# A change to a kernel

A Trainium2 kernel in raw Bass. Each change is traced through the code before it is run; then its result is given, and at the end why.

## The inputs

From the reference program:

~~~python
D_MODEL = 2048
BATCH = 1
SEQ = 256
DEPTH = 1
CTX_LEN = 256
GRID_W = 64
CHUNK = 128
EPS = 1e-6
ADA_CHUNKS = 6
R_HEADS = 8
R_DK = 64
R_DV = 128
R_QK = R_HEADS * R_DK
R_WIDTH = R_HEADS * R_DV
ROPE_BASE = 10000.0
M_HEADS = 4
M_DK = 128
M_DV = 256
M_QK = M_HEADS * M_DK
M_WIDTH = M_HEADS * M_DV
M_CONV = 3
M_N_GATES = 2 * 2 * M_HEADS
P_HEADS = 8
P_NKEYS = 128
P_EXPERTS = P_NKEYS * P_NKEYS
P_DQ = 256
P_TOPK = 16
P_BLOCK = 128
IN_SPLITS = (R_QK, R_QK, R_WIDTH, R_WIDTH, M_QK, M_QK, M_WIDTH, M_WIDTH, M_N_GATES, D_MODEL, D_MODEL)
IN_COLS = 2 * R_QK + 2 * R_WIDTH + 2 * M_QK + 2 * M_WIDTH + M_N_GATES + 2 * D_MODEL
N_MEM = 256
NEG = -1e30
POOL_WINDOWS = (2, 4, 8, 16)
POOL_GROUPS = 4
POOL_GW = D_MODEL // 8
POOL_W = POOL_GROUPS * POOL_GW
SWA_CONFIGS = ((128, 1), (512, 4), (2048, 16))
SWA_GROUPS = 3
SWA_HPG = 4
SWA_HEADS = SWA_GROUPS * SWA_HPG
HEAD_DIM = 128
SWA_QKV = SWA_HEADS * HEAD_DIM
SWA_OUT = SWA_HPG * HEAD_DIM
BLK = 128
GLA_HEADS = 4
def setup_inputs(seed=0):
    out = dict(first_inputs(seed))
    for name, value in second_inputs(seed + 1).items():
        if name != "x":
            out[name + "_2"] = value
    return out
def setup_inputs(seed=0):
    import zlib
    import numpy as np
    out = dict(_drawn_inputs(seed))
    spreads = {}
    factors = {}
    for name, (base, spread) in spreads.items():
        noise = np.random.default_rng([zlib.crc32(name.encode()), seed]).standard_normal(out[name].shape)
        drawn = base * np.exp(spread * noise) if base else spread * noise
        out[name] = jnp.asarray(drawn.astype(out[name].dtype))
    for name, factor in factors.items():
        out[name] = (out[name] * factor).astype(out[name].dtype)
    return out
~~~

## The kernel

This version passes the check below. Parts that the changes do not touch are left out, as marked.

~~~python
from contextlib import ExitStack
import numpy as np
import concourse.bass as bass
from concourse import mybir
F32 = mybir.dt.float32
F32R = mybir.dt.float32r
U32 = mybir.dt.uint32
ALU = mybir.AluOpType
ACT = mybir.ActivationFunctionType
AX = mybir.AxisListType.X
ds = bass.ds
P = 128
T = 256
TB = T // P
D = 2048
KB = D // P
CG = 512
EPS = 1e-6
SLOTS = 4
# ... lines 20 to 25 left out
PEER_H, PEER_K, PEER_TOP = 8, 128, 16
HP = 2 * PEER_H
# ... lines 28 to 41 left out
        self.eng, self.sem, self.n, self.moved = eng, sem, 0, 0
# ... lines 43 to 55 left out
    def sem(name):
        held.append(nc.alloc_semaphore(name=name))
        return held[-1]
# ... lines 59 to 140 left out
def phase_modulation(nc, e):
    ring, ps = e.ring, e.ps
    with ExitStack() as ctx:
        sb = lambda name, shape: ctx.enter_context(nc.sbuf_tensor(name, shape, F32))
        sem = phase_semaphores(nc, ctx)
# ... lines 146 to 172 left out
        def _(act):
# ... lines 174 to 180 left out
            act.dma_start(e.ident[:], io["k_ident"]).then_inc(rows_in, 16)
# ... lines 182 to 200 left out
        def _(dve):
# ... lines 202 to 211 left out
            dve.tensor_reduce(part_sum[:], e.ident[:].rearrange("p (j c) -> p c j", c=TILE_M)[:, 0:2], AX, ALU.add).then_inc(part_ready, 1)
# ... lines 213 to 215 left out
            for c in range(ADA1):
                if c == X_FROM - 1:
                    dve.wait_ge(squares, 4)
                    dve.tensor_scalar(rstd[:], ss[:], 1.0 / D, EPS, ALU.mult, ALU.add).then_inc(var_ready, 1)
# ... lines 220 to 232 left out
        def _(pe):
# ... lines 234 to 236 left out
            pe.transpose(ps[:, 6, 0:92], rows_b[:], e.ident[0:92, 0:92]).then_inc(rows_turned, 1)
            pe.transpose(ps[:, 7, 0:P], rows_a[:], e.ident[:]).then_inc(rows_turned, 1)
# ... lines 239 to 269 left out
def phase_projection(nc, e):
    ring, ps, io = e.ring, e.ps, e.io
    with ExitStack() as ctx:
        sem = phase_semaphores(nc, ctx)
        sb = lambda name, shape, dt=F32: ctx.enter_context(nc.sbuf_tensor(name, shape, dt))
# ... lines 275 to 316 left out
        def _(sp):
            sp.dma_start(cond_bias[:], by_row(io["b_ada"][0, 2 * D:6 * D])).then_inc(cond_bias_in, 16)
# ... lines 319 to 331 left out
            sp.dma_start(by_row(e.mod_rows[0]), cond_rows).then_inc(cond_stored, 16)
            sp.wait_ge(cond_stored, 16)
        @block.scalar
        def _(act):
            act.dma_start(e.gate_bias[:], io["m_gate_bias"][0].rearrange("a b c -> (a b c)").partition_broadcast(P)).then_inc(e.gate_bias_in, 16)
# ... lines 337 to 497 left out
def load_tiles(sp, ring, sources, turn, skip=0):
# ... lines 499 to 527 left out
def gemm_split(pe, ring, split, pieces, m, lhs, banks, wait_free, tb_done):
    n = len(pieces) * TILE_K
    for t, (slot, turn) in enumerate(pieces):
        for h in range(2):
# ... lines 532 to 536 left out
            for tb, out in enumerate(banks):
# ... lines 538 to 547 left out
                elif t == len(pieces) - 1 and h == 1:
# ... lines 549 to 568 left out
def phase_first_block(nc, e):
    ring, ps, io, lat, cxt = e.ring, e.ps, e.io, e.lat, e.cxt
    with ExitStack() as ctx:
        sem = phase_semaphores(nc, ctx)
        sb = lambda name, shape, dt=F32: ctx.enter_context(nc.sbuf_tensor(name, shape, dt))
# ... lines 574 to 580 left out
        N_COLS, N_OUT = len(COLS), D // CG
# ... lines 582 to 588 left out
        GROUPS = N_COLS + 3 * N_OUT
        def group_of(m):
            c, t = divmod(m, SLOTS)
# ... lines 592 to 597 left out
        X, Y, V, U = 4, 5, 6, 7
# ... lines 599 to 639 left out
        h2 = e.h2 = nc.alloc_sbuf_tensor_at("h2_tokens", [P, TB, D], F32, offset=mix_at)
        e.h2_at = mix_at
        early_keys, early_shift = (lambda j: cxt[:, j, 0:HP // 2 * P]), (lambda j: lat[:, j, RK:RK + D // 2])
# ... lines 643 to 688 left out
        def _(sp):
            sp.dma_start(rz, io["ret_decay"][0].rearrange("a h -> (a h)").partition_broadcast(P)).then_inc(tables, 16)
# ... lines 691 to 695 left out
            for c in range(1, N + 1):
# ... lines 697 to 701 left out
                if c == M_GATED // SLOTS + 2:
                    sp.wait_ge(y_ready, 1)
                    for n in range(N_OUT):
                        sp.dma_start(gt1(n), e.mod_rows[0, n * CG:(n + 1) * CG].partition_broadcast(P)).then_inc(late_in, 16)
                        sp.dma_start(x_again(n), tokens_of(io["x"][0])[:, :, n * CG:(n + 1) * CG]).then_inc(late_in, 16)
                if c == W0 + 1:
                    sp.wait_ge(m_turned, FILLS)
                    for n in range(N_OUT):
                        cols = slice(n * CG, (n + 1) * CG)
                        sp.dma_start(scale2(n), e.mod_rows[0, 2 * D:3 * D][cols].partition_broadcast(P)).then_inc(early_in, 16)
                        sp.dma_start(g2(n), io["norm2_g"][0, cols].partition_broadcast(P)).then_inc(early_in, 16)
                    for j in range(2):
                        sp.dma_start(early_keys(j), io["peer_keys"][0].rearrange("h a k d -> k (h a) d")[:, j * HP // 2:(j + 1) * HP // 2]).then_inc(early_in, 16)
                        sp.dma_start(early_shift(j), e.mod_rows[0, D + j * D // 2:D + (j + 1) * D // 2].partition_broadcast(P)).then_inc(early_in, 16)
# ... lines 716 to 720 left out
        def _(pe):
# ... lines 722 to 728 left out
            def dense(m):
                c, t = divmod(m, SLOTS)
# ... lines 731 to 736 left out
                for h, tb in ((0, 0), (1, 0), (0, 1), (1, 1)) if last else ((0, 0), (0, 1), (1, 0), (1, 1)):
# ... lines 738 to 740 left out
                    elif tb == 0:
# ... lines 742 to 757 left out
                    elif last and h == 1:
# ... lines 759 to 766 left out
            def turn_qk(f):
# ... lines 768 to 776 left out
                for a in range(2):
                    for tb in range(TB):
                        j = 2 * (f % 4) + a
                        src = rotated[:, tb, j * P:(j + 1) * P] if f < 4 else lat[:, tb, MO + j * P:MO + (j + 1) * P]
                        tr = pe.transpose(ps[:, turn_bank[f], a * T + tb * P:a * T + (tb + 1) * P], src, e.ident[:])
# ... lines 782 to 814 left out
            def turn_u():
                pe.wait_ge(u_ready, 1)
                pe.wait_ge(y_out, R_HEADS)
                for j in range(J):
                    tr = pe.transpose(ps[0:R, U, j * P:(j + 1) * P], us[:, j], e.ident[:])
                tr.then_inc(u_turned, 1)
            def turn_max():
                pe.wait_ge(max_ready, 1)
                for d in range(2):
                    for tb in range(TB):
                        at = 64 + (d * TB + tb) * R
                        tr = pe.transpose(ps[:, V, at:at + R], M[:, d, tb * P:(tb + 1) * P], e.ident[0:R, 0:R])
                tr.then_inc(max_turned, 1)
            def conv_turn(i):
# ... lines 829 to 833 left out
                for tb in range(TB):
                    at = i % PER_SLOT % 2 * T + tb * P
                    tr = pe.transpose(ps[:, X + i % PER_SLOT // 2, at:at + P], src[:, tb, col:col + P], e.ident[:])
# ... lines 837 to 869 left out
            def turn_y(f):
# ... lines 871 to 874 left out
                for a in range(2):
                    for tb in range(TB):
                        k = 2 * f + a
                        tr = pe.transpose(ps[:, fill_bank(f), a * T + tb * P:a * T + (tb + 1) * P], lat[:, tb, y_cols(k):y_cols(k) + P], e.ident[:])
                tr.then_inc(y_turned, 1)
            def turn_merged(f):
# ... lines 881 to 883 left out
                for a in range(2):
                    for tb in range(TB):
                        tr = pe.transpose(ps[:, fill_bank(f), a * T + tb * P:a * T + (tb + 1) * P],
                                          gate_r(f // 2)[:, tb, (f % 2 * 2 + a) * P:(f % 2 * 2 + a + 1) * P], e.ident[:])
# ... lines 888 to 925 left out
        def _(act):
# ... lines 927 to 1013 left out
            act.activation(ps[:, 6, 0:1], e.ident[:, 0:1], ACT.Sqrt)
            token_squares(N_OUT - 1)
        @block.vector
        def _(dve):
# ... lines 1018 to 1048 left out
            def weigh_ret(h):
                dve.wait_ge(dexp_ready, h + 1)
                for s in range(TB):
                    on = dti[:, h % 2, s, s * P:(s + 1) * P]
                    x = dve.tensor_tensor(on, on, e.ident[:], ALU.add)
# ... lines 1054 to 1274 left out
def rms_stats_on_vector(dve, step, count, ss, rstd, squares, var_ready, root_ready):
    dve.wait_ge(squares, count)
    dve.tensor_scalar(rstd, ss, 1.0 / D, EPS, ALU.mult, ALU.add).then_inc(var_ready, 1)
# ... lines 1278 to 1285 left out
def phase_peer(nc, e):
    ring, ps, io, TOP = e.ring, e.ps, e.io, PEER_TOP
    with ExitStack() as ctx:
        sem = phase_semaphores(nc, ctx)
# ... lines 1290 to 1301 stand in the diff
        assert next_place(nc) == e.h2_at
        sb("h2_place", [P, TB, D])
        h2, qT = e.h2, sb("peer_q_T", [P, 2, T])
        diag = sb("pick_diagonal", [P, 3, P])
        ss, rstd = sb("ss2", [P, TB]), sb("rstd2", [P, TB])
        top_now, top_at = sb("key_top", [P, 2, TOP]), sb("key_top_at", [P, 2, TOP], U32)
        top_key = sb("key_top_number", [P, 2, TOP])
        left = sb("scores_left", [P, T])
        pairs = sb("pair_scores", [P, TOP, TOP])
        best, best_at = sb("pair_top", [P, TOP]), sb("pair_top_at", [P, TOP], U32)
        half, half_f = sb("pair_half", [P, 2, R_PICKS], U32), sb("pair_half_f", [P, 2, R_PICKS])
        hot, key_of = sb("pair_one_hot", [P, R_PICKS, TOP]), sb("picked_key", [P, 2, R_PICKS])
# ... lines 1314 to 1316 left out
        sums, parts = sb("x2_sums", [P, 2, TB]), sb("x2_part_sums", [P, 2, KB // 4])
        var, inverse, unused = sb("x2_var", [P, 2, TB]), sb("x2_inverse", [P, TB]), sb("unused_root", [P, 1])
        pre_rstd = sb("pre_rstd", [P, TB])
        mem_ss, mem_rstd = sb("mem_ss", [P, TB]), sb("mem_rstd", [P, TB])
# ... lines 1321 to 1326 stand in the diff
        FILLS_X = KB // 4
        part = lambda ap, f: ap[:, f * CG:(f + 1) * CG]
        up_sum = ps[:, 4:8].rearrange("p b n -> p (b n)")
        square_out = ps[:, 0:4].rearrange("p b n -> p (b n)")
        var_ready, root_ready = sem("var2_ready"), sem("root2_ready")
        h2_ready, turned, turned_out = sem("h2_ready"), sem("h2_turned"), sem("h2_turned_out")
        q_done, q_out, s_done, s_out = sem("q_done"), sem("q_out"), sem("s_done"), sem("s_out")
        lists_read, shifted, exp_done = sem("lists_read"), sem("softmax_shifted"), sem("softmax_exp")
        picks_ready, weights_ready, go = sem("picks_ready"), sem("weights_ready"), sem("gather_go")
        down_landed = [sem(f"down_landed{s}") for s in range(ROWS)]
# ... lines 1337 to 1342 stand in the diff
        mem_in, mem_squares, mem_var, mem_root = sem("mem_in"), sem("mem_squares"), sem("mem_var"), sem("mem_root")
        mem_inverse, mem_normed, mem_turned, mem_turned_out = sem("mem_inverse"), sem("mem_normed"), sem("mem_turned"), sem("mem_turned_out")
        kv_tb_done, kv_out = sem("kv_tb_done"), sem("kv_out")
        KEY_FILLS, H_FILLS = HP // 4, KB // 4
        KEYS_TURNED, FILLS = KEY_FILLS + H_FILLS, KEY_FILLS + TB * H_FILLS
        TAIL = PER_TB
# ... lines 1349 to 1374 stand in the diff
            sp.dma_start(e.x_rows[:, 1], e.x[:, 1]).then_inc(e.x_kept, 16)
            sp.wait_ge(e.x_kept, 16 * TB)
        @block.gpsimd
        def _(pool):
            for G in range(GROUPS):
                if G % PER_ROUTE == 0:
                    pool.wait_ge(picks_ready, G // PER_ROUTE + 1)
# ... lines 1382 to 1394 left out
                                            bass.IndirectOffsetOnAxis(ap=expert[:, p:p + 1], axis=0)).then_inc(up_landed[p % ROWS], 16)
            for f in range(FILLS_X):
                pool.wait_ge(x2_ready, 1 + f + 1)
# ... lines 1398 to 1410 stand in the diff
                        k = s * TILE_K + kk
# ... lines 1412 to 1419 stand in the diff
                if u >= 2:
                    pe.wait_ge(s_out, u - 1)
                for tb in tbs:
                    mm = pe.matmul(ps[:, 2 + u % 2, tb * P:(tb + 1) * P], qT[:, u % 2, tb * P:(tb + 1) * P], keysT[:, i], start=True, stop=True)
                mm.then_inc(s_done, 1)
            def turn_keys(n, f):
                if n >= 2:
                    pe.wait_ge(turned_out, n - 1)
                for a in range(4):
                    tr = pe.transpose(ps[:, 4 + n % 2, a * P:(a + 1) * P], keys(4 * f + a), e.ident[:])
                tr.then_inc(turned, 1)
            def turn_h2(n, tb, g):
                pe.wait_ge(h2_ready, tb * H_FILLS + g + 1)
                if n >= 2:
                    pe.wait_ge(turned_out, n - 1)
                for a in range(4):
                    tr = pe.transpose(ps[:, 4 + n % 2, a * P:(a + 1) * P], h2[:, tb, (4 * g + a) * P:(4 * g + a + 1) * P], e.ident[:])
                tr.then_inc(turned, 1)
            def turn_xn(tb, f):
# ... lines 1439 to 1442 left out
                for a in range(4):
                    tr = pe.transpose(ps[:, fill % 2, a * P:(a + 1) * P], xn[tb][:, (4 * f + a) * P:(4 * f + a + 1) * P], e.ident[:])
                tr.then_inc(xn_turned, 1)
            turn_keys(0, 0)
# ... lines 1447 to 1467 stand in the diff
                q = p - 1 if G == GROUPS - 1 else p
                pe.wait_ge(up_landed[q % ROWS], in_turn(q))
                if G == PER_TB:
                    pe.wait_ge(sum_taken, 1)
                if G == GROUPS - 1:
# ... lines 1473 to 1476 left out
                for b in range(4):
                    mm = pe.matmul(ps[:, 4 + b], diag[:, G % 2], up[:, p % ROWS, b * CG:(b + 1) * CG],
                                   start=(G % PER_TB == 0), stop=(G % PER_TB == PER_TB - 1), skip_group_check=True)
                    if G == GROUPS - 1:
# ... lines 1481 to 1490 stand in the diff
                    if f >= 2:
                        pe.wait_ge(mem_turned_out, f - 1)
                    for a in range(2):
                        for tb in range(TB):
                            tr = pe.transpose(ps[:, f % 2, (a * TB + tb) * P:(a * TB + tb + 1) * P], mem[tb][:, (2 * f + a) * P:(2 * f + a + 1) * P], e.ident[:])
                    tr.then_inc(mem_turned, 1)
                if 0 <= G - KV < KV_PIECES:
                    n, s, tb = (G - KV) // (SLOTS * TB), (G - KV) // TB % SLOTS, (G - KV) % TB
                    if G == KV:
# ... lines 1500 to 1508 left out
                    elif s == SLOTS - 1:
                        mm.then_inc(kv_tb_done, 1)
                if 0 <= G - (XN + 1) < FILLS_X:
                    if G == XN + 1:
                        pe.wait_ge(kv_out, N_KV * TB)
                    turn_xn(0, G - (XN + 1))
# ... lines 1515 to 1517 left out
        def _(act):
            step = e.act_step
            def copy_query(u):
                i, tbs = UNITS[u]
                if i % NB < NB - 1:
                    act.wait_ge(q_done, q_count(u))
                else:
                    act.wait_ge(ring.used, used_after((i // NB + 1) * SLOTS, base))
                if u >= 2:
                    act.wait_ge(s_done, u - 1)
                cols = slice(tbs[0] * P, (tbs[-1] + 1) * P)
                act.activation(qT[:, u % 2, cols], ps[:, u % 2, cols], ACT.Copy).then_inc(q_out, 1)
            def copy_score(u):
                i, tbs = UNITS[u]
                act.wait_ge(s_done, u + 1)
                cols = slice(tbs[0] * P, (tbs[-1] + 1) * P)
                act.activation(scores[:, i].rearrange("p b k -> p (b k)")[:, cols], ps[:, 2 + u % 2, cols], ACT.Copy).then_inc(s_out, 1)
# ... lines 1535 to 1541 left out
            def softmax_exp(r):
                w = weight[:, r * R_PICKS:(r + 1) * R_PICKS]
                act.wait_ge(shifted, r + 1)
                act.activation(w, w, ACT.Exp).then_inc(exp_done, 1)
# ... lines 1546 to 1548 left out
                act.activation(e.hT_hi[:, 4 * f:4 * f + 4, tb * P:(tb + 1) * P], ps[:, fill % 2].rearrange("p (a t) -> p a t", a=4),
                               ACT.Copy).then_inc(hi_out, 1)
            act.wait_ge(var_ready, 1)
            act.activation(rstd[:], rstd[:], ACT.Sqrt).then_inc(root_ready, 1)
# ... lines 1553 to 1562 stand in the diff
            for g in range(H_FILLS):
                copy_h2(KEYS_TURNED + g, 1, g)
            for u in range(2, 4):
# ... lines 1566 to 1573 stand in the diff
                step(act.activation(gelu[:, first:first + 2], dots[:, first:first + 2], ACT.Gelu))
                if G % PER_ROUTE == 0:
                    act.wait_ge(weights_ready, G // PER_ROUTE + 1)
                act.activation(share[:, first:first + 1], gelu[:, first:first + 1], ACT.Copy, scale=weight[:, first:first + 1]).then_inc(share_ready, 1)
                if G == GROUPS - 1:
                    act.wait_ge(share_ready, G + 1)
                    act.activation(diag[:, 2], e.ident[:], ACT.Copy, scale=share[:, first:first + 1]).then_inc(diag_ready, 1)
                step(act.activation(share[:, first + 1:first + 2], gelu[:, first + 1:first + 2], ACT.Copy, scale=weight[:, first + 1:first + 2]))
# ... lines 1582 to 1608 stand in the diff
                if G == MEM_SCALE - 2:
                    act.wait_ge(mem_var, 1)
                    act.activation(mem_rstd[:], mem_rstd[:], ACT.Sqrt).then_inc(mem_root, 1)
                if 0 <= G - MEM_SCALE < TB:
# ... lines 1613 to 1620 left out
                for n in range(N_KV):
                    if G == KV + (n + 1) * SLOTS * TB + 1:
                        act.wait_ge(kv_tb_done, n + 1)
                        act.wait_ge(ring.used, used_after((N + n + 1) * SLOTS, base))
                        for tb in range(TB):
                            act.activation(e.kv[:, tb, n * CG:(n + 1) * CG], ps[:, 2 * n + tb], ACT.Copy).then_inc(kv_out, 1)
                if 0 <= G - (XN + 2) < FILLS_X:
                    copy_hi(0, G - (XN + 2))
            act.activation(unused[:], e.ident[:, 0:1], ACT.Sqrt)
            for f in range(FILLS_X):
                act.wait_ge(x2_ready, 1 + f + 1)
                act.activation(part(down[:, 1], f), part(acc[:], f), ACT.Square, accum_out=parts[:, 0, f:f + 1]).then_inc(x2_squared, 1)
                if f:
                    act.wait_ge(xf_ready, 1 + f)
                    act.activation(part(down[:, 2], f - 1), part(e.x[:, 1], f - 1), ACT.Square, accum_out=parts[:, 1, f - 1:f]).then_inc(xf_squared, 1)
            act.wait_ge(xf_ready, 1 + FILLS_X)
            act.activation(part(down[:, 2], FILLS_X - 1), part(e.x[:, 1], FILLS_X - 1), ACT.Square, accum_out=parts[:, 1, FILLS_X - 1:]).then_inc(xf_squared, 1)
# ... lines 1638 to 1642 left out
        def _(dve):
            step = e.dve_step
            def key_list(r, a):
                tb, h = divmod(r, PEER_H)
                i = 2 * h + a
                dve.wait_ge(s_out, unit_of(i, tb) + 1)
                top16(dve, step, scores[:, i, tb], left[:, 0:PEER_K], top_now[:, a], top_at[:, a])
                if a == 1:
                    dve.sem_inc(lists_read, 1)
            def pair_list(r):
                wide = [P, TOP, TOP]
                step(dve.tensor_tensor(pairs[:], top_now[:, 0].unsqueeze(2).to_broadcast(wide), top_now[:, 1].unsqueeze(1).to_broadcast(wide), ALU.add))
                top16(dve, step, pairs[:].rearrange("p i j -> p (i j)"), left[:], best, best_at)
                dve.tensor_tensor(weight[:, r * R_PICKS:(r + 1) * R_PICKS], best[:], best[:, 0:1].to_broadcast([P, TOP]), ALU.subtract).then_inc(shifted, 1)
            def pick_numbers(r):
                wide = [P, R_PICKS, TOP]
                step(dve.tensor_copy(top_key[:], top_at[:]))
                step(dve.tensor_scalar(half[:, 0], best_at[:], 4, None, ALU.logical_shift_right))
                step(dve.tensor_scalar(half[:, 1], best_at[:], TOP - 1, None, ALU.bitwise_and))
# ... lines 1662 to 1674 left out
            def add_even(G):
# ... lines 1676 to 1678 left out
                if G % PER_TB == 0:
                    if G:
                        dve.wait_ge(x2_ready, 1)
                    dve.tensor_scalar(acc[:], up[:, p % ROWS], share[:, p:p + 1], None, ALU.mult).then_inc(even_added, 1)
                else:
                    dve.wait_ge(even_added, G)
                    dve.scalar_tensor_tensor(acc[:], up[:, p % ROWS], share[:, p:p + 1], acc[:], ALU.mult, ALU.add).then_inc(even_added, 1)
            def variance_x2(tb):
                step(dve.tensor_scalar(var[:, 0, tb:tb + 1], sums[:, 0, tb:tb + 1], 1.0 / D, EPS, ALU.mult, ALU.add))
                step(dve.reciprocal(inverse[:, tb:tb + 1], var[:, 0, tb:tb + 1]))
            def variance_xf(tb):
                step(dve.scalar_tensor_tensor(var[:, 1, tb:tb + 1], sums[:, 1, tb:tb + 1], 1.0 / D, inverse[:, tb:tb + 1], ALU.mult, ALU.mult))
# ... lines 1691 to 1695 left out
            def copy_lo(tb, f):
                fill = tb * FILLS_X + f
                dve.wait_ge(hi_out, fill + 1)
                if f == 0:
                    dve.wait_ge(e.x_kept, 16 * (tb + 1))
# ... lines 1701 to 1703 left out
            dve.tensor_scalar(rstd[:], ss[:], 1.0 / D, EPS, ALU.mult, ALU.add).then_inc(var_ready, 1)
            dve.wait_ge(root_ready, 1)
            step(dve.reciprocal(rstd[:], rstd[:]))
            for tb in range(TB):
                for f in range(H_FILLS):
                    dve.scalar_tensor_tensor(part(h2[:, tb], f), part(h2[:, tb], f), rstd[:, tb:tb + 1], shift2(f), ALU.mult, ALU.add).then_inc(h2_ready, 1)
            dve.wait_ge(h2_ready, TB * H_FILLS)
            for a in range(2):
                key_list(0, a)
            pair_list(0)
            pick_numbers(0)
            normalize(0)
            for G in range(GROUPS):
                for p in (2 * G, 2 * G + 1):
# ... lines 1718 to 1751 stand in the diff
                    dve.scalar_tensor_tensor(xn[0], e.x[:, 0], pre_rstd[:, 0:1], g_pre, ALU.mult, ALU.mult).then_inc(xn_ready, 1)
                if 0 <= G - (XN + 2) < FILLS_X:
                    copy_lo(0, G - (XN + 2))
                if G == MEM_SCALE - 3:
                    dve.wait_ge(mem_squares, TB)
                    dve.tensor_scalar(mem_rstd[:], mem_ss[:], 1.0 / D, EPS, ALU.mult, ALU.add).then_inc(mem_var, 1)
# ... lines 1758 to 1760 left out
            dve.wait_ge(even_added, GROUPS - 1)
            step(dve.tensor_tensor(acc[:], acc[:], gt2, ALU.mult))
            step(dve.tensor_tensor(e.x[:, 1], e.x[:, 1], acc[:], ALU.add))
            for f in range(FILLS_X):
                dve.wait_ge(bank_summed, f + 1)
                step(dve.tensor_tensor(part(acc[:], f), ps[:, 4 + f], part(gt2, f), ALU.mult))
                dve.tensor_tensor(part(acc[:], f), part(e.x[:, 1], f), part(acc[:], f), ALU.add).then_inc(x2_ready, 1)
            dve.wait_ge(x2_squared, 1 + FILLS_X)
            step(dve.tensor_reduce(sums[:, 0, 1:2], parts[:, 0], AX, ALU.add))
            variance_x2(1)
            dve.wait_ge(xf_squared, 1 + FILLS_X)
            step(dve.tensor_reduce(sums[:, 1, 1:2], parts[:, 1], AX, ALU.add))
            variance_xf(1)
            inverse_roots(1)
            for f in range(FILLS_X + 1):
                if f < FILLS_X:
                    dve.scalar_tensor_tensor(part(xn[1], f), part(e.x[:, 1], f), pre_rstd[:, 1:2], part(g_pre, f), ALU.mult, ALU.mult).then_inc(xn_ready, 1)
# ... lines 1778 to 1782 left out
    ring.turn += N + N_KV
def phase_second_projection(nc, e):
    ring, ps, io, p2 = e.ring, e.ps, e.io, e.p2
    with ExitStack() as ctx:
        sem = phase_semaphores(nc, ctx)
        sb = lambda name, shape, dt=F32: ctx.enter_context(nc.sbuf_tensor(name, shape, dt))
# ... lines 1789 to 1802 left out
        key = lambda n, b: p2[:, b, SK + n * P:SK + (n + 1) * P] if n < NSWA else e.kv[:, b, (n - NSWA) * P:(n - NSWA + 1) * P]
        value = lambda n, b: p2[:, b, SV + n * P:SV + (n + 1) * P] if n < NSWA else e.kv[:, b, 512 + (n - NSWA) * P:512 + (n - NSWA + 1) * P]
# ... lines 1805 to 1810 left out
        H, DV, C = 4, 256, 64
# ... lines 1812 to 1830 left out
        G, W = len(POOL_WINDOWS), 2 * P
# ... lines 1832 to 1840 left out
        qk_turned, qk_out, s_done, sc_ready, neg_ready = sem("qk_turned"), sem("qk_out"), sem("att_s_done"), sem("sc_ready"), sem("neg_ready")
# ... lines 1842 to 1853 left out
        def _(sp):
# ... lines 1855 to 1861 left out
            sp.dma_start(gain, io["g_gla_2"][0].partition_broadcast(P)).then_inc(gla_in, 16)
            for c in range(1, N):
# ... lines 1864 to 1868 left out
                if c == LSE_AT // SLOTS + 1:
# ... lines 1870 to 1872 left out
                    for a in range(2):
                        sp.dma_start(p2[:, a, SK:SK + 4 * W].rearrange("p (g d) -> p g d", d=W),
                                     io["w_pool_2"][0, 2 * a:2 * a + 2].rearrange("g (b c) d -> c (g b) d", c=P)).then_inc(pool_in, 16)
                        sp.dma_start(p2[:, a, SV + G * T:SV + G * T + 2 * W], io["pool_scale_2"][0, a * 2 * W:(a + 1) * 2 * W].partition_broadcast(P)).then_inc(pool_in, 16)
# ... lines 1877 to 1883 left out
        def _(pe):
            X, Y, V, U = 4, 5, 6, 7
            def dense(m):
                c, t = divmod(m, SLOTS)
# ... lines 1888 to 1915 left out
            def turn_qk(n):
# ... lines 1917 to 1919 left out
                for b in range(TB):
                    pe.transpose(ps[:, X, b * P:(b + 1) * P], p2[:, b, q_at(n):q_at(n) + P], e.ident[:])
                for b in range(TB):
                    tr = pe.transpose(ps[:, X, T + b * P:T + (b + 1) * P], key(n, b), e.ident[:])
                tr.then_inc(qk_turned, 1)
            def scores(n):
# ... lines 1926 to 1930 left out
                mm.then_inc(s_done, 1)
            def turn_ex(n):
                pe.wait_ge(exp_ready, TB * (n + 1))
                for b in range(TB):
                    for tb in range(TB):
                        tr = pe.transpose(ps[:, X, b * T + tb * P:b * T + (tb + 1) * P], sc[:, tb, b * P:(b + 1) * P], e.ident[:])
# ... lines 1937 to 1951 left out
            def gla_turn(h):
# ... lines 1953 to 1956 left out
                for a, first in enumerate((CQ, CK)):
                    for tb in range(TB):
                        tr = pe.transpose(ps[:, V, a * T + tb * P:a * T + (tb + 1) * P], p2[:, tb, first + h * P:first + (h + 1) * P], e.ident[:])
                tr.then_inc(gla_turned, 1)
            def gla_scores(h):
# ... lines 1962 to 1964 left out
                for tb in range(TB):
                    tr = pe.transpose(ps[:, U, tb * P:(tb + 1) * P], rest(h)[:, tb * P:(tb + 1) * P], e.ident[:])
# ... lines 1967 to 2041 left out
        def _(act):
            X, Y, U = 4, 5, 7
# ... lines 2044 to 2046 left out
            def copy_qk(n):
                act.wait_ge(qk_turned, n + 1)
                if n >= 1:
                    act.wait_ge(s_done, n)
# ... lines 2051 to 2070 left out
            for m in range(SLOTS_ALL):
# ... lines 2072 to 2121 left out
                for g in range(G):
                    if m == POOL_AT[g]:
                        act.wait_ge(pooled, g + 1)
                        act.wait_ge(s_done, NH)
# ... lines 2126 to 2130 left out
        def _(dve):
            step = e.dve_step
            Y, V, U = 5, 6, 7
# ... lines 2134 to 2141 left out
            def scale_scores(n):
                dve.wait_ge(s_done, n + 1)
# ... lines 2144 to 2181 left out
            for m in range(SLOTS_ALL):
# ... lines 2183 to 2208 left out
                for h in range(H):
# ... lines 2210 to 2247 left out
                    if m == GLA_AT[h] + 2:
                        dve.wait_ge(kv_done, h + 1)
                        for c in range(NC - 1):
                            kv = ps[:, V, DV:2 * DV] if c == 1 else ps[:, U, c // 2 * DV:(c // 2 + 1) * DV]
                            if c == 0:
                                x = dve.tensor_copy(state[c], kv)
                            else:
                                x = dve.scalar_tensor_tensor(state[c], state[c - 1], decay[:, c:c + 1], kv, ALU.mult, ALU.add)
# ... lines 2256 to 2286 left out
def phase_second_merge(nc, e):
    ring, ps, io, p2 = e.ring, e.ps, e.io, e.p2
    with ExitStack() as ctx:
        sem = phase_semaphores(nc, ctx)
        sb = lambda name, shape: ctx.enter_context(nc.sbuf_tensor(name, shape, F32))
# ... lines 2292 to 2300 left out
        base, N = ring.turn, D // CG
# ... lines 2302 to 2312 left out
        merged, x_again = p2[:, :, 0:D], p2[:, :, 0:D]
        Y_HI, Y_LO, M_HI, M_LO = SQ, SQ + YB * P, SQ + YB * P, SQ + (YB + KB) * P
        BIAS, POST = Y_LO + YB * P, Y_LO + YB * P + N_BRANCH * CG
        o = p2[:, :, Y_HI:Y_HI + D]
        b_row = [p2[:, j, BIAS:POST].rearrange("p (b n) -> p b n", b=N_BRANCH) for j in range(2)]
        g_post = p2[:, :, POST:POST + D // 2]
# ... lines 2319 to 2325 left out
        def sources(n):
            out, cols = [], ds(n * CG, CG)
            for b, (w, _, blocks) in enumerate(branches):
                logits = w_in[:, G_LOGIT + b * D:G_LOGIT + (b + 1) * D]
# ... lines 2330 to 2333 left out
        def _(sp):
# ... lines 2335 to 2340 left out
            sp.dma_start(x_again, e.x_rows).then_inc(x_back, 16)
# ... lines 2342 to 2354 left out
        def _(pe):
            pe.sem_inc(split.free, split.free_after(0))
            def turn(fill, f, source):
                if fill >= 2:
                    pe.wait_ge(lo_out, fill - 1)
                for a in range(2):
                    for tb in range(TB):
                        at = (a * TB + tb) * P
                        tr = pe.transpose(ps[:, 6 + fill % 2, at:at + P], source(2 * f + a, tb), e.ident[:])
# ... lines 2364 to 2386 left out
        def _(act):
# ... lines 2388 to 2397 left out
            act.dma_start(g_post, io["g_post_2"][0].rearrange("(a n) -> a n", a=2).partition_broadcast(P)).then_inc(post_in, 16)
# ... lines 2399 to 2402 left out
            with act.Fori(0, N // 2) as i:
                pieces = pieces_of(0, 2 * tiles, i * ROUND + base)
                for m in range(2 * tiles):
                    for j in range(2):
                        if m == 6 * j:
                            act.wait_ge(logit_ready, i * PER + (AHEAD - (1 - j) * N_BRANCH * TB))
                            act.dma_start(b_row[j], io["b_merge_2"][0][:, ds((i * 2 + j) * CG, CG)].partition_broadcast(P)).then_inc(b_in[j], 16)
# ... lines 2410 to 2488 left out
def build(nc, io, out):
    with ExitStack() as ctx:
        sb = lambda name, shape, dt=F32: ctx.enter_context(nc.sbuf_tensor(name, shape, dt))
        rounded = lambda name, shape, at: nc.alloc_sbuf_tensor_at(name, shape, F32R, offset=at)
        sem = lambda name: ctx.enter_context(nc.semaphore(name))
        e = Shared()
        e.io, e.out = io, out
# ... lines 2496 to 2502 left out
        e.ident = sb("identity", [P, P])
# ... lines 2504 to 2508 left out
        e.dve_step = Steps(nc.vector, sem("dve_steps"))
        e.pool_step = Steps(nc.gpsimd, sem("pool_steps"))
        e.act_step = Steps(nc.scalar, sem("act_steps"))
        e.final_rstd, e.x_kept = sb("final_rstd", [P, TB]), sem("x_kept")
        e.iota16, e.ss2 = sb("iota16", [P, PEER_TOP]), sb("x1_square_sums", [P, TB, D // CG])
        e.mod_rows = nc.dram_tensor("mod_rows", (1, 4 * D), F32, kind="Internal").ap()
        e.x_rows = nc.dram_tensor("x_rows", (P, TB, D), F32, kind="Internal").ap()
# ... lines 2516 to 2534 left out
        e.kv = sb("mem_kv", [P, TB, 2 * MEM_W])
# ... lines 2536 to 2547 left out
def kernel(**inputs):
# ... lines 2549 to 2553 left out
    io = {
        name: nc.dram_tensor(name, a.shape, mybir.dt.from_np(a.dtype), kind="ExternalInput").ap() for name, a in arrays.items()}
# ... lines 2556 to 2559 left out
~~~

## The check

Each version is built for the chip and then run in the instruction-level simulator with its race detector on. The run must end, and the outputs must be finite and agree with the reference within bounds. A version can fail by a data race, a semaphore race, a deadlock, NaN or inf, wrong values, a read of memory that it has not written, or a refusal by the build. The simulator fills memory that was never written with NaN and refuses most reads of bytes that still belong to an earlier tile. The race detector takes semaphore waits and drains, with what follows from them, as order. Queue order serves between TensorE's matmuls and transposes, except in the row-tile case below; on another engine it does not order a compute instruction's write after an earlier compute instruction's read, whatever the distance. It also counts as data races, when nothing orders them, two engines on one PSUM bank and 32-partition quadrant, reads included; two matmuls from different row tiles of one tiling mode into one bank and quadrant; and two Pool instructions in which different Q7 cores both read or both write the same 16 partitions, the cores being counted from each operand's start partition. A wait on an engine's compute instruction covers its earlier compute instructions. Most reads of SBUF or PSUM bytes last written under another tensor's name are refused, padding included.

## Change 1, to the kernel above

~~~diff
--- before.py
+++ after.py
@@ -1290,12 +1290,20 @@
         sb = lambda name, shape, dt=F32: ctx.enter_context(nc.sbuf_tensor(name, shape, dt))
         base, N, NB = ring.turn, HP * PEER_K // CG, CG // P
         GROUPS, ROWS = TB * PICKS // 2, 4
-        PER_TB, PER_ROUTE, PACE = GROUPS // TB, TOP // 2, 4
+        PER_TB, PER_ROUTE = GROUPS // TB, TOP // 2
         ROUTES, R_PICKS = GROUPS // PER_ROUTE, TOP
         UNITS = [(i, (tb,)) for tb in range(TB) for i in range(2)] + [(i, (0, 1)) for i in range(2, HP)]
         unit_of = lambda i, tb: 2 * tb + i if i < 2 else i + 2
         q_count = lambda u: sum(1 for i, _ in UNITS[:u + 1] if i % NB < NB - 1)
-        EARLY = 5
+        PARTS, SPREAD_FROM = 4, 6
+        def query_parts(G):
+            if G < 2:
+                return ((4, 2), (4, 3), (5, 0)) if G == 0 else ((5, 1), (5, 2), (5, 3))
+            u, part = divmod(G - 2, PARTS)
+            return ((SPREAD_FROM + u, part),) if SPREAD_FROM + u < len(UNITS) else ()
+        query_ends = lambda G: [u for u, part in query_parts(G) if part == PARTS - 1] if G >= 0 else []
+        def lists_at(r):
+            return 8 * r - 6 if r < PEER_H else 8 * PEER_H - 6 + 6 * (r - PEER_H)
         down, up = sb("down_rows", [P, ROWS, D]), sb("up_rows", [P, ROWS, D])
         scores, acc = sb("key_scores", [P, HP, TB, PEER_K]), sb("expert_sum", [P, D])
         keysT = sb("keys_T", [P, HP, P])
@@ -1321,6 +1329,7 @@
         shift2 = lambda f: e.lat[:, f // 2, RK + f % 2 * CG:RK + (f % 2 + 1) * CG]
         keys = lambda i: e.cxt[:, i // (HP // 2), i % (HP // 2) * P:(i % (HP // 2) + 1) * P]
         gt2, final_g = (scores[:, j * HP // 2:(j + 1) * HP // 2].rearrange("p i b k -> p (i b k)") for j in range(2))
+        gt2_first = e.kv[:].rearrange("p b n -> p (b n)")
         mem = (keysT[:].rearrange("p a k -> p (a k)"), h2[:, 0])
         memT, N_KV = e.hT, 2 * MEM_W // CG
         g_pre, xn = mem[0], (h2[:, 0], down[:, 0])
@@ -1337,6 +1346,7 @@
         up_landed = [sem(f"up_landed{s}") for s in range(ROWS)]
         dot_done, share_ready, diag_ready = sem("dot_done"), sem("share_ready"), sem("diag_ready")
         even_added, odd_added, sum_taken = sem("even_added"), sem("odd_added"), sem("sum_taken")
+        gt2_first_in = sem("gt2_first_in")
         tail_in, x2_ready, x2_squared, xf_ready, xf_squared = sem("tail_rows_in"), sem("x2_ready"), sem("x2_squared"), sem("xf_ready"), sem("xf_squared")
         x2_var, x2_root, bank_summed = sem("x2_var_ready"), sem("x2_root_ready"), sem("bank_summed")
         g_pre_in, xn_ready, xn_turned, hi_out, lo_out = sem("g_pre_in"), sem("pre_xn_ready"), sem("pre_xn_turned"), sem("pre_hi_out"), sem("pre_lo_out")
@@ -1349,26 +1359,31 @@
         MEM_SQUARES, MEM_SCALE, MEM_TURN = TAIL + 6, TAIL + 11, TAIL + 13
         KV = MEM_TURN + KB // 2 + 1
         KV_PIECES = N_KV * SLOTS * TB
-        XN = KV + KV_PIECES + 2
+        LISTS_END = lists_at(ROUTES - 1) + 2
+        XF = max(LISTS_END + 4, KV + KV_PIECES + 2)
+        XN = XF + 7
         in_turn = lambda p: 16 * (p // ROWS + 1)
         block = ctx.enter_context(nc.Block())
         @block.sync
         def _(sp):
+            sp.wait_ge(h2_ready, TB * H_FILLS)
+            sp.dma_start(gt2_first, e.mod_rows[0, 3 * D:4 * D].partition_broadcast(P)).then_inc(gt2_first_in, 16)
             for n in range(1, N):
                 load_tiles(sp, ring, turn_of(io["peer_query"][0], slice(n * CG, (n + 1) * CG)), base + n)
             load_tiles(sp, ring, turn_of(io["w_mem_kv_2"][0], slice(0, CG)), base + N)
-            sp.wait_ge(lists_read, ROUTES)
-            sp.dma_start(gt2, e.mod_rows[0, 3 * D:4 * D].partition_broadcast(P)).then_inc(tail_in, 16)
-            sp.dma_start(final_g, io["final_g"].partition_broadcast(P)).then_inc(tail_in, 16)
+            sp.wait_ge(s_done, len(UNITS))
             sp.dma_start(mem[0], io["mem_2"][0, 0:P]).then_inc(mem_in, 16)
             sp.wait_ge(dot_done, PICKS)
             sp.dma_start(mem[1], io["mem_2"][0, P:2 * P]).then_inc(mem_in, 16)
-            sp.wait_ge(xf_ready, 1)
-            sp.dma_start(e.x_rows[:, 0], e.x[:, 0]).then_inc(e.x_kept, 16)
             for n in range(1, N_KV):
                 load_tiles(sp, ring, turn_of(io["w_mem_kv_2"][0], slice(n * CG, (n + 1) * CG)), base + N + n)
             sp.wait_ge(mem_turned, KB // 2)
             sp.dma_start(g_pre, io["g_pre_2"][0].partition_broadcast(P)).then_inc(g_pre_in, 16)
+            sp.wait_ge(lists_read, ROUTES)
+            sp.dma_start(gt2, e.mod_rows[0, 3 * D:4 * D].partition_broadcast(P)).then_inc(tail_in, 16)
+            sp.dma_start(final_g, io["final_g"].partition_broadcast(P)).then_inc(tail_in, 16)
+            sp.wait_ge(xf_ready, 1)
+            sp.dma_start(e.x_rows[:, 0], e.x[:, 0]).then_inc(e.x_kept, 16)
             sp.wait_ge(dot_done, TB * PICKS - ROWS)
             load_tiles(sp, ring, turn_of(io["w_in_2"][0], slice(SECOND_CHUNKS[0], SECOND_CHUNKS[0] + CG)), base + N + N_KV)
             sp.wait_ge(xf_ready, 1 + FILLS_X)
@@ -1398,13 +1413,13 @@
                 pool.tensor_tensor(part(e.x[:, 1], f), part(acc[:], f), part(final_g, f), ALU.mult).then_inc(xf_ready, 1)
         @block.tensor
         def _(pe):
-            def query(u):
+            def query(u, parts):
                 i, tbs = UNITS[u]
                 n, nb = divmod(i, NB)
-                if u >= 2:
-                    pe.wait_ge(q_out, u - 1)
                 cols = slice(tbs[0] * P, (tbs[-1] + 1) * P)
-                for s in range(SLOTS):
+                for s in parts:
+                    if s == 0 and u >= 2:
+                        pe.wait_ge(q_out, u - 1)
                     if nb == 0:
                         ring.arrived(pe, s, base + n)
                     for kk in range(TILE_K):
@@ -1412,8 +1427,8 @@
                         mm = pe.matmul(ps[:, u % 2, cols], ring.tile[:, s, kk, nb * P:(nb + 1) * P], e.hT[:, k, cols], start=(k == 0), stop=(k == KB - 1))
                     if nb == NB - 1:
                         mm.then_inc(ring.used, 1)
-                if nb < NB - 1:
-                    mm.then_inc(q_done, 1)
+                    elif s == SLOTS - 1:
+                        mm.then_inc(q_done, 1)
             def score(u):
                 i, tbs = UNITS[u]
                 pe.wait_ge(q_out, u + 1)
@@ -1447,21 +1462,21 @@
             for g in range(H_FILLS):
                 turn_h2(1 + g, 0, g)
             pe.wait_ge(turned_out, 1 + H_FILLS)
-            for u in range(2):
-                query(u)
-            for u in range(2):
-                score(u)
+            query(0, range(PARTS))
+            query(1, range(PARTS // 2))
+            score(0)
+            query(1, range(PARTS // 2, PARTS))
+            score(1)
             for f in range(1, KEY_FILLS):
                 turn_keys(H_FILLS + f, f)
             for g in range(H_FILLS):
                 turn_h2(KEYS_TURNED + g, 1, g)
             pe.wait_ge(turned_out, FILLS)
             for u in range(2, 4):
-                query(u)
+                query(u, range(PARTS))
             for u in range(2, 4):
                 score(u)
-            query(4)
-            score(4)
+            query(4, range(PARTS // 2))
             for G in range(GROUPS):
                 p = 2 * G + 1
                 pe.wait_ge(diag_ready, G + 1)
@@ -1481,10 +1496,10 @@
                         mm.then_inc(bank_summed, 1)
                 if G < GROUPS - 1:
                     mm.then_inc(odd_added, 1)
-                if G % 2 == 0 and EARLY + G // 2 < len(UNITS):
-                    query(EARLY + G // 2)
-                if G % 2 == 1 and EARLY + G // 2 < len(UNITS):
-                    score(EARLY + G // 2)
+                for u in query_ends(G - 1):
+                    score(u)
+                for u, part_of in query_parts(G):
+                    query(u, (part_of,))
                 if 0 <= G - MEM_TURN < KB // 2:
                     f = G - MEM_TURN
                     pe.wait_ge(mem_normed, TB)
@@ -1553,10 +1568,10 @@
             copy_keys(0, 0)
             for g in range(H_FILLS):
                 copy_h2(1 + g, 0, g)
-            for u in range(2):
-                copy_query(u)
-            for u in range(2):
-                copy_score(u)
+            copy_query(0)
+            copy_score(0)
+            copy_query(1)
+            copy_score(1)
             for f in range(1, KEY_FILLS):
                 copy_keys(H_FILLS + f, f)
             softmax_exp(0)
@@ -1566,8 +1581,7 @@
                 copy_query(u)
             for u in range(2, 4):
                 copy_score(u)
-            copy_query(4)
-            copy_score(4)
+            act.activation(unused[:], e.ident[:, 0:1], ACT.Gelu)
             for G in range(GROUPS):
                 first = 2 * G
                 act.wait_ge(dot_done, first + 2)
@@ -1582,27 +1596,28 @@
                 if G >= 2:
                     act.wait_ge(odd_added, G - 1)
                 act.activation(diag[:, G % 2], e.ident[:], ACT.Copy, scale=share[:, first + 1:first + 2]).then_inc(diag_ready, 1)
-                if G % 2 == 1 and EARLY + G // 2 < len(UNITS):
-                    copy_query(EARLY + G // 2)
-                elif G and G % 2 == 0 and EARLY - 1 + G // 2 < len(UNITS):
-                    copy_score(EARLY - 1 + G // 2)
-                r, at = divmod(G, PACE)
-                if 1 <= r < ROUTES and at == 1:
-                    softmax_exp(r)
+                for u in query_ends(G - 1):
+                    copy_score(u)
+                for u in query_ends(G):
+                    copy_query(u)
+                for r in range(1, ROUTES):
+                    if G == lists_at(r) + 3:
+                        softmax_exp(r)
                 if G == TAIL + 2:
                     act.wait_ge(x2_ready, 1)
                     act.activation(square_out, e.x[:, 0], ACT.Square, accum_out=sums[:, 0, 0:1]).then_inc(x2_squared, 1)
-                if G == TAIL + 4:
+                if G == XF + 1:
                     act.wait_ge(xf_ready, 1)
                     act.wait_ge(x2_squared, 1)
+                    act.wait_ge(kv_out, N_KV * TB)
                     act.activation(square_out, e.x[:, 0], ACT.Square, accum_out=sums[:, 1, 0:1]).then_inc(xf_squared, 1)
-                if G == TAIL + 8:
+                if G == XF + 4:
                     act.wait_ge(x2_var, 1)
                     act.activation(var[:, :, 0], var[:, :, 0], ACT.Sqrt).then_inc(x2_root, 1)
                 if 0 <= G - MEM_SQUARES < TB:
                     j = G - MEM_SQUARES
                     act.wait_ge(mem_in, 32)
-                    act.wait_ge(xf_squared, 1)
+                    act.wait_ge(x2_squared, 1)
                     if j:
                         act.wait_ge(mem_squares, j)
                     act.activation(square_out, mem[j], ACT.Square, accum_out=mem_ss[:, j:j + 1]).then_inc(mem_squares, 1)
@@ -1718,34 +1733,35 @@
                     dve.wait_ge(down_landed[p % ROWS], in_turn(p))
                     dve.tensor_tensor_reduce(down[:, p % ROWS], down[:, p % ROWS], h2[:, G // PER_TB], 1.0, 0.0, ALU.mult, ALU.add,
                                              dots[:, p:p + 1]).then_inc(dot_done, 1)
-                r, at = divmod(G, PACE)
-                if 1 <= r < ROUTES:
-                    if at == 0:
+                for r in range(1, ROUTES):
+                    at = G - lists_at(r)
+                    if at == 2:
                         pair_list(r)
-                    if at == 1:
+                    if at == 3:
                         pick_numbers(r)
-                    if at == 2:
+                    if at == 4:
                         normalize(r)
-                if r + 1 < ROUTES and at >= 2:
-                    key_list(r + 1, at - 2)
+                    if at in (0, 1):
+                        key_list(r, at)
                 if G == TAIL:
                     dve.wait_ge(even_added, PER_TB)
                     dve.wait_ge(odd_added, PER_TB)
                     dve.tensor_tensor(acc[:], acc[:], up_sum, ALU.add).then_inc(sum_taken, 1)
-                    dve.wait_ge(tail_in, 32)
+                    dve.wait_ge(gt2_first_in, 16)
                     dve.wait_ge(sum_taken, 1)
-                    step(dve.tensor_tensor(acc[:], acc[:], gt2, ALU.mult))
+                    step(dve.tensor_tensor(acc[:], acc[:], gt2_first, ALU.mult))
                     dve.tensor_tensor(e.x[:, 0], e.x[:, 0], acc[:], ALU.add).then_inc(x2_ready, 1)
                 if G < GROUPS - 1:
                     add_even(G)
-                if G == TAIL + 3:
+                if G == XF:
                     dve.wait_ge(x2_squared, 1)
+                    dve.wait_ge(tail_in, 32)
                     dve.tensor_tensor(e.x[:, 0], e.x[:, 0], final_g, ALU.mult).then_inc(xf_ready, 1)
-                if G == TAIL + 6:
+                if G == XF + 3:
                     dve.wait_ge(xf_squared, 1)
                     variance_x2(0)
                     variance_xf(0)
-                if G == TAIL + 10:
+                if G == XF + 6:
                     inverse_roots(0)
                 if G == XN:
                     dve.wait_ge(g_pre_in, 16)
~~~

### Trace

1. Hunks in order.
 - Constants: `PACE` and `EARLY` go; `query_parts`, `query_ends`, `lists_at` come.
 - `gt2_first` is a flat view of `e.kv`, with new semaphore `gt2_first_in`.
 - `XF` is new and `XN` moves.
 - SP: a new DMA into `e.kv`; the `gt2`, `final_g` and x_rows DMAs move later; `mem[0]` now waits on `s_done`.
 - PE: `query(u, parts)` is split by ring slot (banks 0/1), and scores (banks 2/3) are interleaved.
 - ACT: new order of `copy_query`/`copy_score`, a dummy Gelu into `unused`, moved softmax and xf squares, and a `kv_out` wait before `square_out`.
 - DVE: new list schedule, `gt2_first` at TAIL, xf work at XF.

2. Numbers. PICKS is taken as 8·16 = 128, its definition being unprinted; this fits `TB * PICKS // 2` with 16 routes of 16. GROUPS = 128, PER_TB = TAIL = 64, PER_ROUTE = 8, ROUTES = 16, N = 4, NB = 4, UNITS has 18 entries. `e.kv` has values at 512..1023, so 2·MEM_W = 1024 and N_KV = 2. MEM_SQUARES = 70, MEM_SCALE = 75, MEM_TURN = 77, KV = 86, KV_PIECES = 16. `lists_at`: r=1 gives 2, r=7 gives 50, r=8 gives 58, r=15 gives 100. LISTS_END = 102, XF = max(106, 104) = 106, XN = 113.

3. Are all query parts issued once? Unit 4: parts 0, 1 before the loop, 2, 3 at G=0. Unit 5: part 0 at G=0, parts 1..3 at G=1. Unit 6: G=2..5. Unit 17: G=46..49. G=50 gives unit 18, which is excluded. `query_ends` gives [4], [5], then unit 6 at G=5 and unit 17 at G=49. Every unit ends once, with its score one group later.

4. Could a split unit lose a count? `ring.used` still increments per slot when nb == 3, and `elif s == SLOTS - 1` fires q_done once otherwise. Unit 5 part 0 (i=3) releases slot 0 at G=0, after unit 4's part 0, already issued before the loop. Unit 6 needs chunk 1, which SP loads without waiting on any later group.

5. PSUM reuse in queries. `if s == 0 and u >= 2: pe.wait_ge(q_out, u - 1)` protects bank u%2. Unit 5 at G=0 needs q_out 4, met by copy_query(3) before the loop. Unit 6 at G=2 needs 5, met at ACT G=0. Unit 7 at G=6 needs 6, met at G=1. Only one unit is open per bank, and the score goes to another bank, so no `first_mm` clears an open sum; the Trainium skill's PSUM page makes the zero region one bank by the written quadrants. ACT reads bank u%2 while PE fills the other.

6. Does the start order lock? PE: query 0, half of query 1, score 0 (q_out 1), rest of query 1, score 1 (q_out 2). ACT: copy_query(0) on q_done 1, copy_score(0) on s_done 1, copy_query(1) on q_done 2, copy_score(1). Each waits only on something already issued. In the loop, ACT at G issues diag_ready G+1 before copy_score, and PE at G needs just that, then scores the unit whose query ACT copied at G-1, then runs the query parts ACT awaits next. No cycle.

7. Lists. key_list(1,0) at G=2 needs s_out 5, from ACT G=1; key_list(1,1) at G=3 needs 6, from ACT G=2. For r=2: unit 6 is copied at G=6 and read at 10, unit 7 copied at 10 and read at 11. For r=7: unit 17 copied at 50, read at 51. Routes 8 on use units 2, 3 and the shared units, all present. Picks come at 8r-3, before group 8r; r=8 picks at 61, r=9 at 67 before 72, r=15 at 103 before 120. softmax at L+3 follows pair_list at L+2, and normalize at L+4 follows it. Starts are 6 or 8 apart and a list takes 5 groups, so the shared `top_now`, `best` and `left` never hold two routes. Their readers are stepped or have later stepped work before the next write.

8. Is `gt2_first` written before its read, and free of other users? SP writes it under the `mem_kv` name from `mod_rows`, whose store was awaited in the projection phase. 2·1024 = 2048 = D elements fit. DVE waits `gt2_first_in` 16 at G=64. ACT overwrites `e.kv` first at G=95; before that, at G=66, it waited `x2_ready`, incremented after the stepped multiply. ACT writes all four quarters, so the next phase finds real kv values. The allocations around `e.kv` are left out; it is an ordinary `sb` tensor. SP's initial wait on h2_ready 8 needs only DVE and ACT's root, not a later tile load.

9. `mem[0]` overlays keysT. `s_done` 18 means the last score matmul read it; ACT's key copies precede through `turned_out`. `mem[1]` overlays h2[:, 0] and waits dot_done 128, while the PE transposes of h2 precede s_done 18. Both DMAs share mem_in but the reader waits for 32, the full total, in line with the DMA page's rule on full counts.

10. Could SP now starve someone? It reaches kv chunk 1 once PE frees slots from G=87, g_pre after mem_turned 8 (G=84), gt2/final_g after lists_read 16 (DVE G=101), and x_rows after xf_ready at G=106. DVE needs tail_in 32 at 106, g_pre_in at 113, x_kept 16 at 115. All are reachable. The scores bytes are last read by key_list(15,1), so gt2 does not land early. Pool's final_g reads follow x2_ready 2, after DVE's tail_in wait.

11. `square_out` covers banks 0..3. At G=66 ACT writes after its own copies of unit 17: s_out 18 was awaited by DVE at 51 and dot_done returns it to ACT. At G=70 the wait on x2_squared 1 replaces the one on xf_squared, the only earlier square now being x2. At G=107 the banks hold the kv sums; `act.wait_ge(kv_out, N_KV * TB)` awaits the copies at 95 and 103, covering ACT's reads and the PE writes. PE next touches banks 0/1 at G=114, after diag_ready 115, which covers ACT's square at 107.

12. The xf chain: DVE 106 multiplies after x2_squared; ACT 107 squares; DVE 109 takes variances; ACT 110 roots; DVE 112 inverts; DVE 113 writes xn over h2[:, 0], after g_pre_in, which implies mem_turned 8. The x_rows store reads `e.x[:, 0]` before copy_lo's x_kept wait. xf_ready 1 can come only from DVE, Pool's increments needing x2_ready 2. The last copy_hi and copy_lo fall at G=118, under 128.

13. The dummy Gelu writes `unused` [P,1] from ident, both SBUF. The later Sqrt writes it again; ACT's wait on its own share_ready at G=127 covers the first. Hidden uses of PACE or EARLY cannot be seen and are not assumed.

14. No fault follows from the printed lines. The riskiest new access is the xf square into banks 0..3 at G=107, closed by the kv_out wait, followed by the early `gt2` copy in `e.kv`, closed by gt2_first_in and x2_ready. The forecast is that the version passes.

Verdict before the run: it passes the check (chance of passing: 87 in 100).

### Result

The version passed the check. It also gave the right result on a Trainium2 chip.

## Why change 1 passed

A near version failed with a data race:

~~~text
RaceCondition: Single-core race (core 0)
READ(lat_cols) without proper synchronization with prior op WRITE(mem_kv) that updates gt2_first_in to 16, but this READ only waited on gt2_first_in >= 0 since its last clear or decrement (2 increments before that are not counted). The prior op is SDMA packets on HWDGE queue of SP (qSPDynamicHW) engines 0,1,2,3,4,5,6,7,8,9,10,11,12,13,14,15 (#306 on engine 0).
Prior Instruction I-8184 :  SP DMACopy out=[dt.float32@mem_kv_set:[[2048, 128], [1, 2048]]] in=[dt.float32@mod_rows_set+6144:[[0, 128], [1, 2048]]] queue=qSPDynamicHW mode=Copy oob_is_err=True cce_op=AluOpType.bypass single_packet=False ant_dge_precooked=True  update:S[gt2_first_in]+=16
[cut]
~~~

From that version to this one:

~~~diff
--- before.py
+++ after.py
@@ -1367,4 +1367,5 @@
         @block.sync
         def _(sp):
+            sp.wait_ge(h2_ready, TB * H_FILLS)
             sp.dma_start(gt2_first, e.mod_rows[0, 3 * D:4 * D].partition_broadcast(P)).then_inc(gt2_first_in, 16)
             for n in range(1, N):
~~~

SP starts the early copy into `gt2_first`, a flat view of `e.kv`, ahead of all its weight loads. The near version lacked only `sp.wait_ge(h2_ready, TB * H_FILLS)`. Its message pairs that DMA, a WRITE(mem_kv) of 2048 floats per partition, with a READ(lat_cols). The two names therefore share bytes.

The reading instruction is cut off. It is likely the `dve.scalar_tensor_tensor` with `shift2(f)`, since `shift2` is a slice of `e.lat` and each of those instructions increments `h2_ready`. There are 2·4 = 8 of them, so the added wait for 8 holds the copy until the last shift read has completed. Without the wait, the copy could replace the shift values before they were used. No chip run of the near version is shown.

The deciding rule comes from the message: an overwrite under another name must be ordered after the earlier tensor's reads. The DMA page adds that the issuing sequencer does any semaphore wait before dispatch, so a wait placed before `dma_start` holds the transfer back.

After the copy, `dve.wait_ge(gt2_first_in, 16)` guards the multiply at G=64. ACT refills `e.kv` first at G=95, after its wait on `x2_ready` at G=66. This version passed both the check and the chip run.

The trace in hindsight. The forecast was right, but its reasons missed the closest risk. Step 8 asked whether the bytes were free of other users, then rested on left-out allocations: "it is an ordinary `sb` tensor". The message shows that those bytes also carry `lat_cols`. The step tested the h2_ready wait only for deadlock, and step 14 omits it from what closes the early copy.

Step 6 is false in "PE at G needs just that": PE also waits on `up_landed`, and at G=64 on `sum_taken`. Step 12's "The last copy_hi and copy_lo fall at G=118" is true of block 0 only: `xn[1]` is still written after the loop.

The pass settles step 2's assumed PICKS only as far as the schedule working, and step 13's doubt about hidden uses of PACE or EARLY.

To carry over. When a DMA is moved early into a tensor that may overlay another, find the last reads under the older name and check that the issuing queue waits before `dma_start` for their full count or for something that covers them, as well as checking the new data's own reader.
